# A change to a kernel

A Trainium2 kernel in Tile. Each change is traced through the code before it is run; then its result is given, and at the end why.

## The inputs

From the reference program:

~~~python
D_MODEL = 1024
BATCH = 1
SEQ = 256
DEPTH = 1
POOL_WINDOWS = (2, 4, 8, 16)
POOL_GROUPS = 4
POOL_GC = 64
POOL_W = POOL_GROUPS * POOL_GC
M_HEADS = 4
M_DH = 64
M_W = M_HEADS * M_DH
M_CONV = 4
M_CHUNK = 128
A_HEADS = 8
A_DH = 64
A_W = A_HEADS * A_DH
MOBA_BLOCK = 256
MOBA_TOPK = 3
Q_BLOCK = 128
MIX_W = POOL_W + M_W + A_W
OFF_MQK = POOL_W
OFF_MV = OFF_MQK + 2 * M_W
OFF_MO = OFF_MV + M_W
OFF_MI = OFF_MO + M_W
OFF_MF = OFF_MI + M_HEADS
OFF_A = OFF_MF + M_HEADS
IN_W = OFF_A + 3 * A_W
D_FF = 2816
FFN_CONV = 3
EPS = 1e-6
kernel_name = 'hybrid_pool_mlstm_moba_convffn'
_drawn_inputs = setup_inputs
def setup_inputs(seed: int = 0) -> dict:
    key = jax.random.key(seed)
    ks = jax.random.split(key, 18)
    nrm = jax.random.normal
    f32 = jnp.float32
    return {
        'x': nrm(ks[0], (BATCH, SEQ, D_MODEL), f32),
        'ln1_g': 1.0 + 0.02 * nrm(ks[1], (DEPTH, D_MODEL), f32),
        'w_in': nrm(ks[2], (DEPTH, D_MODEL, IN_W), f32) * D_MODEL ** -0.5,
        'pool_w': nrm(ks[3], (DEPTH, POOL_GROUPS, POOL_GC, POOL_GC), f32) * POOL_GC ** -0.5,
        'pool_scale': 1.0 + 0.1 * nrm(ks[4], (DEPTH, POOL_W), f32),
        'm_conv': nrm(ks[5], (DEPTH, M_CONV, 2 * M_W), f32) * M_CONV ** -0.5,
        'm_b_i': 0.1 * nrm(ks[6], (DEPTH, M_HEADS), f32),
        'm_b_f': jnp.linspace(3.0, 6.0, M_HEADS, dtype=f32)[None, :] + 0.01 * nrm(ks[7], (DEPTH, M_HEADS), f32),
        'm_norm_g': 1.0 + 0.02 * nrm(ks[8], (DEPTH, M_W), f32),
        'a_q_g': 1.0 + 0.02 * nrm(ks[9], (DEPTH, A_DH), f32),
        'a_k_g': 1.0 + 0.02 * nrm(ks[10], (DEPTH, A_DH), f32),
        'w_out': nrm(ks[11], (DEPTH, MIX_W, D_MODEL), f32) * MIX_W ** -0.5,
        'ln2_g': 1.0 + 0.02 * nrm(ks[12], (DEPTH, D_MODEL), f32),
        'w_up': nrm(ks[13], (DEPTH, D_MODEL, 2 * D_FF), f32) * D_MODEL ** -0.5,
        'ffn_conv': nrm(ks[14], (DEPTH, FFN_CONV, 2 * D_FF), f32) * FFN_CONV ** -0.5,
        'w_down': nrm(ks[15], (DEPTH, D_FF, D_MODEL), f32) * D_FF ** -0.5,
    }
def setup_inputs(seed=0):
    import zlib
    import numpy as np
    out = dict(_drawn_inputs(seed))
    spreads = {}
    factors = {'ln1_g': 3.854,
     'm_b_i': 195.212,
     'm_norm_g': 29.081,
     'a_q_g': 8.0,
     'a_k_g': 8.0,
     'ln2_g': 4.284}
    for name, (base, spread) in spreads.items():
        noise = np.random.default_rng([zlib.crc32(name.encode()), seed]).standard_normal(out[name].shape)
        drawn = base * np.exp(spread * noise) if base else spread * noise
        out[name] = __import__('jax').numpy.asarray(drawn.astype(out[name].dtype))
    for name, factor in factors.items():
        out[name] = (out[name] * factor).astype(out[name].dtype)
    return out
~~~

## The kernel

This version passes the check below. Parts that the changes do not touch are left out, as marked.

~~~python
from contextlib import ExitStack
import numpy as np
import concourse.bass as bass
import concourse.tile as tile
from concourse import mybir
from concourse._compat import with_exitstack
F32 = mybir.dt.float32
F32R = mybir.dt.float32r
BF16 = mybir.dt.bfloat16
AF = mybir.ActivationFunctionType
ALU = mybir.AluOpType
AX = mybir.AxisListType
P = 128
S = 256
D = 1024
KT = D // P
NT = S // P
# ... lines 18 to 21 left out
WIN = (2, 4, 8, 16)
# ... lines 23 to 35 left out
PLACE = {
# ... lines 37 to 41 left out
    7): 3.064854, ("sa", 1): 3.1, ("of", 0, 5): 3.25, ("of", 1, 5): 3.3, ("hi", 1, 0): 3.4, ("of", 0, 6): 3.45,
    ("lo", 1, 0): 3.5, ("hi", 1, 1): 3.55, ("lo", 1, 1): 3.6, ("of", 1, 6): 3.65, ("of", 0, 7): 3.7, ("of", 1,
    7): 3.75, ("sa", 2): 3.8, ("sa", 3): 3.85, ("hi", 1, 2): 3.9, ("lo", 1, 2): 3.92, ("h", 3): 3.934091, ("l",
    3): 3.95, ("hi", 1, 3): 4.667, "n1s": 5.06357, "sum": 5.16357, "setup": 5.29657, ("hi", 2, 0): 5.465431,
    "ld": 5.510634, ("lo", 1, 3): 5.56357, "n1g": 6.375886, "n1n": 6.376586, ("lo", 2, 0): 6.442435, ("hi", 2,
    1): 6.443135, ("of", 1): 6.502359, ("vi", 0): 6.667, ("lo", 2, 1): 6.702359, ("hi", 3, 0): 7.751561, ("vi",
    1): 7.8, ("lo", 3, 0): 9.2, ("of", 0): 9.4, "pg": 9.6, "ga": 9.8, "gain": 10.2, "gm": 10.4, "rbt":
    10.465689, "rb": 10.466389, "gs": 10.6, "bm": 10.8, ("hi", 3, 1): 11.2, ("lo", 3, 1): 11.4, ("hi", 4, 0):
    12.6, "br": 12.641628, ("hi", 5, 0): 12.657334, "gc": 12.8, ("hi", 4, 1): 12.891099, ("hi", 5, 1):
    12.891799, ("cz", "mq", 0): 13.25, ("lo", 4, 0): 13.5, ("cz", "mq", 1): 13.667496, "gco": 13.75, ("lo", 5,
    0): 14.5, ("cy", "mq", 0): 16.22563, ("hi", 6, 1): 16.431567, ("cy", "mq", 1): 16.681567, ("hi", 6, 0):
    16.900324, "gce": 17.336131, ("lo", 4, 1): 17.536131, ("ct", "mq", 0): 18.923608, ("lo", 6, 1): 19.123608,
    ("ct", "mq", 1): 19.333, ("lo", 5, 1): 19.356876, ("hi", 7, 0): 19.573608, ("cz", "mk", 0): 19.756439,
    ("hi", 7, 1): 19.974283, ("lo", 6, 0): 20.129047, ("cz", "mk", 1): 20.129747, ("cy", "mk", 0): 20.210096,
# ... lines 56 to 85 stand in the diff
    "B", 0): 42.929, ("ex", "B", 0): 43.2, ("pt", "A", 1, 1): 43.4, ("PT", "A", 1, 0): 43.6, ("av", "B", 1):
    44.066788, ("S", "B", 1): 44.121934, ("lo", 12, 0): 44.333, ("mx", "B", 1): 44.667, ("pt", "A", 1, 0): 45.5,
    ("av", "A", 1): 45.947298, ("O", "A", 0): 46.25, ("O", "A", 1): 46.375, ("hi", 14, 1): 46.625, ("lo", 14,
    1): 46.829552, ("lo", 12, 1): 46.875, ("ex", "B", 1): 48.333, ("dv", "B", 1): 48.667, ("oh", "A", 1):
    49.333, ("dv", "B", 0): 49.867136, ("ol", "A", 1): 50.077, ("da", "B", 1): 50.154, ("PT", "B", 1, 0):
    50.231, ("hi", 14, 0): 50.308, ("lo", 13, 1): 50.385, ("da", "B", 0): 50.462, ("PT", "B", 0, 0): 50.538,
    ("oh", "A", 0): 50.846, ("PT", "B", 0, 1): 50.905698, ("ol", "A", 0): 50.923, ("PT", "B", 1, 1): 50.982698,
    ("pt", "B", 0, 0): 51.1, ("lo", 14, 0): 51.169245, ("pt", "B", 1, 1): 51.2, ("pt", "B", 0, 1): 51.242237,
    ("pt", "B", 1, 0): 51.3, ("hi", 16, 0): 51.4, ("O", "B", 0): 51.6, ("lo", 16, 0): 51.7, ("hi", 15, 0):
    51.868274, ("O", "B", 1): 51.9, ("lo", 15, 0): 52.333, ("oh", "B", 0): 52.667, ("oh", "B", 1): 53.25, ("ol",
    "B", 1): 53.5, ("ol", "B", 0): 53.75, ("hi", 16, 1): 57.06196, ("hi", 15, 1): 58.81196, ("lo", 16, 1):
    59.06196, ("lo", 15, 1): 59.31196, "n2a": 61.227888, "n2t": 61.561888, "n2r": 62.144888, "n2f": 62.5, "n2e":
    62.75, "n2b": 63.05,
}
SPLITS = (4.6, 5.6, 7.6, 9.6, 10.6, 11.6, 12.6, 13.6, 14.6, 16.6)
IN_UNITS = ["of", "vi", "mq", "mk", "A0", "A1", "pool", "B0", "B1", "V0", "V1"]
PAIRS = {"A": ("akA", "aqA"), "B": ("akB", "aqB"), "V": ("avA", "avB")}
OUT_K = [0, 2, 4, 6]
N_IN = len(IN_UNITS)
N_OUT = len(OUT_K)
N_DOWN = D_FF // 256
U_OUT = N_IN
U_UP = U_OUT + N_OUT
# ... lines 109 to 115 stand in the diff
Q_MC = Q_G2 + KT
Q_PS = Q_MC + 16
Q_GQ = Q_PS + 2
Q_GK = Q_GQ + 1
Q_BI = Q_GK + 1
Q_BF = Q_BI + 1
Q_FC = Q_BF + 1
Q_END = Q_FC + 3 * 2 * NPAIR
@with_exitstack
def kernel_body(
    ctx: ExitStack,
    tc: tile.TileContext,
# ... lines 128 to 134 left out
):
    nc = tc.nc
    cpool = ctx.enter_context(tc.tile_pool(name="cpool", bufs=1))
    wpool = ctx.enter_context(tc.tile_pool(name="wpool", bufs=3))
    first_half = ExitStack()
    tpool = first_half.enter_context(tc.tile_pool(name="tpool", bufs=2))
    dpool = ctx.enter_context(tc.tile_pool(name="dpool", bufs=1, space=bass.MemoryType.DRAM))
    psum = ctx.enter_context(tc.tile_pool(name="psum", bufs=4, space=bass.MemoryType.PSUM))
    mix = ExitStack()
    psum_m = mix.enter_context(tc.tile_pool(name="psum_m", bufs=4, space=bass.MemoryType.PSUM))
    mpool = first_half.enter_context(tc.tile_pool(name="mpool", bufs=1))
    ctx.enter_context(tc.manual_schedule())
    def big(name):
        return tpool.tile([P, D], F32, tag="big", name=name, bufs=3)
    def mid(name, n=S):
        return tpool.tile([P, 384], F32, tag="mid", name=name, bufs=7)[:, :n]
    def mm(shape, name):
        return psum_m.tile(shape, F32, tag="mm", name=name, bufs=4)
    def aux(shape, name):
        return psum.tile(shape, F32, tag="aux", name=name, bufs=4)
    hi_t, lo_t, raw_t, home = {}, {}, {}, {}
    more_raw = []
    def unit_cols(u):
        return UMAX if u < N_IN and IN_UNITS[u] in ("vi", "of") else 2048
    s_far, s_raw = {}, {}
    later = [(U_DOWN + i, x) for i in range(N_DOWN) for x in range(1 + (i in SEVEN))]
    def load(u, at=None):
        x = 0
        if u >= U_DOWN:
            if not later:
                return
            u, x = later.pop(0)
        n = 2048 if x else 3 * 512 if u - U_DOWN in SEVEN else unit_cols(u)
        raw = at
        if at is None:
            raw = wpool.tile([P, UMAX], F32, tag="raw", name=f"{('raw', 'sum')[x]}{u}", bufs=RAW_BUFS)
        home[u, x] = at
# ... lines 172 to 180 left out
    def split_hi(u, part, parts):
        if u not in hi_t:
            hi_t[u] = wpool.tile([P, SLOT], F32R, tag="hi", name=f"hi{u}", bufs=HL_BUFS)
        n = unit_cols(u)
        s = slice(part * n // parts, (part + 1) * n // parts)
        nc.scalar.activation(hi_t[u][:, s], raw_t[u][:, s], AF.Copy)
    def split_lo(u, part, parts):
        if u not in lo_t:
            lo_t[u] = wpool.tile([P, SLOT], F32R, tag="lo", name=f"lo{u}", bufs=HL_BUFS)
        n = unit_cols(u)
        s = slice(part * n // parts, (part + 1) * n // parts)
# ... lines 192 to 200 left out
    ones = mpool.tile([P, P], F32, name="ones")
    par = cpool.tile([P, Q_END], F32, name="par")
    con = mpool.tile([P, C_END], F32, name="con")
    nc.gpsimd.memset(ones, 1.0)
    nc.gpsimd.affine_select(ident, ones, [[-1, P]], ALU.is_equal, 0.0, base=0, channel_multiplier=1)
    head = [wpool.tile([P, UMAX], F32, tag="raw", name=f"head{q}", bufs=RAW_BUFS) for q in range(2)]
# ... lines 207 to 211 left out
        return blocks[k // 4][:, k % 4, S:]
    raw_t[1] = wpool.tile([P, UMAX], F32, tag="raw", name="raw1", bufs=RAW_BUFS)
    def first_load(p):
        a, b = PARTS[p]
        c = slice(KT * (a > 0) + HB * a, KT + HB * b)
        d = slice(KT * (0 < a < 4) + HB * (a % 4), KT * (a < 4) + HB * (a % 4 + b - a))
        nc.sync.dma_start(head[a // 4][:, d], xt[:, c])
    for p in range(len(PARTS)):
        first_load(p)
    for a in (0, 4):
        c = slice(a * UMAX // KT, (a + 4) * UMAX // KT)
        nc.sync.dma_start(raw_t[1][:, c], wg[:, c])
# ... lines 224 to 230 stand in the diff
    def table(name):
        nc.scalar.preload_act_table_set(name)
    def hi_lo(hi, lo, src):
        nc.scalar.activation(hi, src, AF.Copy)
        nc.vector.tensor_sub(lo, src, hi.bitcast(F32))
    def rsqrt(v, shape, tag):
        r = tpool.tile(shape, F32, tag=f"{tag}r0", name=f"{tag}r0")
        t = tpool.tile(shape, F32, tag=f"{tag}nt", name=f"{tag}nt")
        nc.scalar.activation(t, v, AF.Ln)
        nc.scalar.activation(r, t, AF.Exp, scale=-0.5)
        nc.vector.scalar_tensor_tensor(t, r, -0.5, r, op0=ALU.mult, op1=ALU.mult)
        nc.vector.tensor_mul(t, t, v)
# ... lines 243 to 247 left out
    def norm_square(t, c, parts, tag):
        if c == 0:
            sst[t] = tpool.tile([P, parts], F32, tag=f"ss{parts}", name=f"{tag}ss{t}")
# ... lines 251 to 253 left out
    def norm_sum(t, tag):
        ss = sst[t]
        v = tpool.tile([P, 1], F32, tag="ssv", name=f"{tag}v{t}")
# ... lines 257 to 260 left out
    def norm_apply(t, tag):
        r = rsqrt(sst[t], [P, 1], "row")
        xn = big(f"{tag}xn{t}")
        for c in range(2):
            s = slice(c * 512, c * 512 + 512)
# ... lines 266 to 272 left out
    def norm_transpose(t, tag):
        if t:
            up_t["r", t] = aux([P, 512], f"upr{t}")
        pts = [aux([P, 3, P], f"{tag}pt{t}_{b}") for b in range(3)]
# ... lines 277 to 279 left out
    def norm_evict(t, pts, g, ks=range(KT)):
        for k in [NORM_ORDER[i] for i in ks]:
            dh = h_hi[:, k, t * P:(t + 1) * P]
            dl = h_lo[:, k, t * P:(t + 1) * P]
            pt = pts[k // 3][:, k % 3, :]
            nc.scalar.activation(dh, pt, AF.Copy, scale=g[:, k:k + 1])
            nc.vector.scalar_tensor_tensor(dl, pt, g[:, k:k + 1], dh.bitcast(F32), op0=ALU.mult, op1=ALU.subtract)
# ... lines 287 to 296 left out
    def product_rows(u, dst, t, ks=range(KT)):
        hw, lw = operand(hi_t, u), operand(lo_t, u)
        ts_ = slice(t * P, (t + 1) * P)
        for two in zip(ks[::2], ks[1::2]):
            for k in two:
                nc.tensor.matmul(dst, h_hi[:, k, ts_], hw[:, k, :], start=k == 0, stop=False)
                nc.tensor.matmul(dst, h_lo[:, k, ts_], hw[:, k, :], start=False, stop=False)
            for k in two:
# ... lines 305 to 313 left out
    h_fb = wpool.tile([P, SLOT], F32, tag="hi", name="h_f", bufs=HL_BUFS)
    h_f = h_fb[:, :KT * S].rearrange("p (k c) -> p k c", c=S)
    sq1 = wpool.tile([P, SLOT], F32, tag="lo", name="sq1", bufs=HL_BUFS)[:, :KT * S]
    sqk = sq1.rearrange("p (k c) -> p k c", c=S)
    rb = mpool.tile([P, S], F32, name="rb")
# ... lines 319 to 321 left out
    def first_hi(q):
        ks = slice(*QUARTERS[q])
        nc.scalar.activation(h_hi[:, ks, :], h_f[:, ks, :], AF.Copy)
    def first_lo(q):
        ks = slice(*QUARTERS[q])
# ... lines 327 to 332 left out
    n1v = tpool.tile([P, NT], F32, tag="n1v", name="n1v")
    def first_square(q):
        ks = slice(*QUARTERS[q])
# ... lines 336 to 346 left out
    def first_factors():
        r = newton("n1")
        for t in range(NT):
            r_t[t] = r[:, t:t + 1]
            diag = mid(f"diag{t}", P)
# ... lines 352 to 358 left out
    def factors():
        nc.scalar.activation(rb, r_t["b"], AF.Copy)
    pieces = {}
    def put(key, f, *after, at=None):
        place = PLACE.get(key, at)
        if place is None:
            place = max(pieces[a][0] for a in after) + STEP
        for a in after:
            assert pieces[a][0] < place, (key, a)
        pieces[key] = (place, f, after)
    mix_hi = mpool.tile([P, KT, S], F32R, name="mix_hi")
    mix_lo = mpool.tile([P, KT, S], F32R, name="mix_lo")
    mask = mpool.tile([P, S], F32, name="mask")
    mb = mpool.tile([P, 3, 4, P], F32, name="mb")
    gg = mpool.tile([P, 1], F32, name="gg")
    v_aug = mpool.tile([P, NT, 4, 65], F32, name="v_aug")
    gates = mpool.tile([P, NT, 8], F32, name="gates")
    gm = mpool.tile([P, NT, 256], F32, name="gm")
    rows = mpool.tile([4, 2, S], F32, name="rows")
    cols = mpool.tile([P, NT, 8], F32, name="cols")
    av = mpool.tile([P, NT, 512], F32, name="av")
    ps_t, sb = {}, {}
# ... lines 381 to 388 left out
    def setup_gain():
        nc.vector.scalar_tensor_tensor(gg, pcol(Q_GQ), 0.125, pcol(Q_GK), op0=ALU.mult, op1=ALU.mult)
# ... lines 391 to 395 left out
    def bulk_pair(name, t, half):
# ... lines 397 to 402 left out
        dst, ts_ = ps_t[name[0], t], slice(t * P, (t + 1) * P)
# ... lines 404 to 418 left out
            nc.tensor.matmul(ps_t["of", t], h_f[:, k, t * P:(t + 1) * P], wk(k), start=k == 0, stop=k == KT - 1)
    def evict_of(t):
        ps = ps_t["of", t]
        nc.scalar.activation(gates[:, t, 4:8], ps[:, 256:260], AF.Copy, scale=r_t[t])
        nc.scalar.activation(gm[:, t, :], ps[:, :256], AF.Copy, scale=r_t[t])
    def evict_vi(t):
        ps = ps_t["vi", t]
        nc.scalar.activation(gates[:, t, 0:4], ps[:, 256:260], AF.Copy, scale=r_t[t])
        nc.scalar.activation(v_aug[:, t, :, :64], ps[:, :256].rearrange("p (h e) -> p h e", e=64), AF.Copy,
                             scale=r_t[t])
    def conv_z(name, j):
        z = tpool.tile([P, S], F32, tag="cz", name=f"{name}z{j}")
        nc.vector.tensor_mul(z, ps_t[name, j], rb)
        sb["z", name, j] = z
    def conv_y(name, j):
        y = mpool.tile([P, S], F32, name=f"{name}T{j}")
        nc.scalar.activation(y, sb["z", name, j], AF.Copy, scale=pcol(Q_MC + (0 if name == "mq" else 2) + j + 12))
        sb[name, j] = y
# ... lines 437 to 460 left out
        nc.scalar.activation(r, t, AF.Exp, scale=-0.5)
# ... lines 462 to 472 left out
    def head_sums(name, t):
        if t == 0:
            sb["ss", name] = tpool.tile([P, NT, 4], F32, tag=name[:2] + "ss", name=f"{name}ss")
# ... lines 476 to 482 left out
    def evict_q(name, t):
        q = mid(f"{name}{t}")
        nc.scalar.activation(q, ps_t[name, t], AF.Copy, scale=r_t[t])
# ... lines 486 to 493 left out
    def evict_k(g, t):
        k = mid(f"kn{g}{t}")
# ... lines 496 to 499 left out
    def qk_t(name):
        pt = aux([P, 2, S], f"{name}T")
        for j in range(2):
            for t in range(NT):
                nc.tensor.transpose(pt[:, j, t * P:(t + 1) * P], sb["row", name, t][:, j * P:(j + 1) * P], ident)
        ps_t["T", name] = pt
    def qk_out(name, j):
        y = mpool.tile([P, S], F32, name=f"{name}T{j}")
        nc.scalar.activation(y, ps_t["T", name][:, j, :], AF.Copy, scale=gg if name[1] == "k" else 1.0)
        sb[name, j] = y
    def evict_av(name, t):
        c = 256 * (name == "avB")
        nc.scalar.activation(av[:, t, c:c + 256], ps_t[name, t], AF.Copy, scale=r_t[t])
# ... lines 513 to 520 left out
    def gate_logs():
        fa = mid("fa")[:4, :]
        nc.scalar.activation(fa, ps_t["pg"][:, 1, :], AF.Abs, bias=b_f)
        nc.scalar.activation(fa, fa, AF.Exp, scale=-1.0)
        nc.scalar.activation(fa, fa, AF.Ln, bias=1.0)
        sb["fa"] = fa
    def gate_min():
        sb["mn"] = mid("mn")[:4, :]
        nc.vector.tensor_scalar(sb["mn"], ps_t["pg"][:, 1, :], b_f, 0.0, op0=ALU.add, op1=ALU.min)
    def gate_scans():
        mr = mid("mr", 384)[:4, :]
        nc.vector.tensor_tensor_scan(gc, sb["mn"], sb["fa"], 0.0, op0=ALU.add, op1=ALU.subtract)
        nc.vector.scalar_tensor_tensor(ar, ps_t["pg"][:, 0, :], b_i, gc, op0=ALU.add, op1=ALU.subtract)
        nc.vector.tensor_tensor_scan(mr[:, P:], ar, ar, 0.0, op0=ALU.max, op1=ALU.max)
        nc.vector.tensor_copy(mr[:, :P], mr[:, S:])
        nc.vector.tensor_add(gc, gc, mr[:, P:])
        sb["mr"] = mr
    def spread_max():
        sb["far"] = dpool.tile([3, 4, P], F32, name="far")
        nc.sync.dma_start(sb["far"].rearrange("b h c -> h b c"), sb["mr"].rearrange("h (b c) -> h b c", c=P))
# ... lines 541 to 551 left out
    def gate_cols_exp():
        nc.scalar.activation(cols[:, :, 4:8], ps_t["mcols"][:, :, 4:8], AF.Exp, scale=-1.0)
    def decay(h):
        e = mb[:, :, h, :]
        nc.scalar.activation(e[:, 1:], e[:, 1:], AF.Exp, bias=cols[:, 0, h:h + 1], scale=-1.0)
        nc.scalar.activation(e[:, 0], e[:, 0], AF.Exp, bias=cols[:, 1, h:h + 1], scale=-1.0)
        sb["wt", h] = e
    def mscore_t(j):
        for half in range(2):
            ps_t["mS", 2 * j + half] = aux([P, 3, P], f"mS{2 * j + half}")
        q, k = sb["mq", j], sb["mk", j]
        for s, o in ((0, slice(1, 3)), (1, 0)):
            for half in range(2):
                hs = slice(64 * half, 64 * half + 64)
                nc.tensor.matmul(ps_t["mS", 2 * j + half][:, o], k[hs, s * P:(s + 1) * P], q[hs, s * P:],
                                 start=True, stop=True)
    def mscore(h):
        e = sb["wt", h]
        nc.vector.scalar_tensor_tensor(e, ps_t["mS", h], 0.125, e, op0=ALU.mult, op1=ALU.mult)
    def mnum_t(t):
        pn = aux([P, 4, 65], f"num{t}")
        for h in range(4):
            e = sb["wt", h]
# ... lines 575 to 580 left out
    def mnum(t):
        pn = ps_t["num", t]
        num, den = pn[:, :, :64], pn[:, :, 64]
        rho = tpool.tile([P, 4], F32, tag="rho", name=f"rho{t}")
# ... lines 585 to 587 left out
        hm = mid(f"hm{t}").rearrange("p (h e) -> p h e", e=64)
        nc.vector.tensor_tensor(hm, num, rho.unsqueeze(2).to_broadcast([P, 4, 64]), op=ALU.mult)
        sb["hm", t] = hm
    def mnum_squares(t):
        sq = mid(f"hsq{t}").rearrange("p (h e) -> p h e", e=64)
        nc.scalar.activation(sq, sb["hm", t], AF.Square)
        sb["hsq", t] = sq
    def mnum_sums(t):
        v = tpool.tile([P, 4], F32, tag="hv", name=f"hv{t}")
# ... lines 597 to 599 left out
    def mnum_guess(t):
        guess(("hm", t), sb["hv", t], [P, 4], "hm")
    def mnorm(t):
        hm, r = sb["hm", t], newton(("hm", t))
        nc.vector.tensor_tensor(hm, hm, r.unsqueeze(2).to_broadcast([P, 4, 64]), op=ALU.mult)
        hf = hm.rearrange("p h e -> p (h e)")
        nc.vector.tensor_mul(hf, hf, gm[:, t, :])
        sb["hf", t] = hf
    def mout_t(t):
        pt = aux([P, 2, P], f"hmT{t}")
        for j in range(2):
            nc.tensor.transpose(pt[:, j, :], sb["hf", t][:, j * P:(j + 1) * P], ident)
        ps_t["hmT", t] = pt
    def out_hi(dst, key):
        nc.scalar.activation(mix_hi[dst], ps_t[key], AF.Copy)
    def out_lo(dst, key):
        nc.vector.tensor_sub(mix_lo[dst], ps_t[key], mix_hi[dst].bitcast(F32))
    spans = ((0, slice(0, P)), (1, slice(P, 384)))
    def score_t(g, j):
        q, k = sb["aq" + g, j], sb["ak" + g, j]
        pss = [aux([P, 384], f"S{g}{j}{half}") for half in range(2)]
        for o, t in ((slice(0, P), slice(0, P)), (slice(P, 384), slice(P, S))):
            for half in range(2):
                hs = slice(64 * half, 64 * half + 64)
                nc.tensor.matmul(pss[half][:, o], q[hs, t], k[hs, :t.stop], start=True, stop=True)
        ps_t["S", g, j] = pss
    def prob_max(g, j):
        pss, rq = ps_t["S", g, j], sb["rq", g]
        mx = tpool.tile([P, 2, NT], F32, tag="mx", name=f"mx{g}{j}")
        pr = big(f"pr{g}{j}")[:, :768].rearrange("p (h c) -> p h c", c=384)
        sb["pr", g, j] = pr
        for half in range(2):
            for t, s in spans:
                nc.vector.tensor_tensor_reduce(pr[:, half, s], pss[half][:, s], mask[:, P - P * t:], 1.0, 3 * NEG,
                                               op0=ALU.add, op1=ALU.max, accum_out=mx[:, half, t:t + 1])
        for half in range(2):
            nc.vector.scalar_tensor_tensor(mx[:, half, :], mx[:, half, :], -1.0, rq[:, :, 2 * j + half],
                                           op0=ALU.mult, op1=ALU.mult)
        sb["mx", g, j] = mx
    def prob_exp(g, j):
        pr, rq, mx = sb["pr", g, j], sb["rq", g], sb["mx", g, j]
        sm = tpool.tile([P, 2, NT], F32, tag="sm", name=f"sm{g}{j}")
        for half in range(2):
            for t, s in spans:
                nc.scalar.activation(pr[:, half, s], pr[:, half, s], AF.Exp, bias=mx[:, half, t:t + 1],
                                     scale=rq[:, t, 2 * j + half:2 * j + half + 1],
# ... lines 646 to 652 left out
    def prob_div_act(g, j):
        pr, sm = sb["pr", g, j]
        for t, s in spans:
            nc.scalar.activation(pr[:, 0, s], pr[:, 0, s], AF.Copy, scale=sm[:, 0, t:t + 1])
    def probs_t(g, j, half):
        pr = sb["pr", g, j][0]
        pt = aux([P, 384], f"PT{g}{j}{half}")
        for c in range(0, 384, P):
            nc.tensor.transpose(pt[:, c:c + P], pr[:, half, c:c + P], ident)
        ps_t["PT", g, j, half] = pt
    def probs_sb(g, j, half):
        p = mid(f"pts{g}{j}{half}", 384)
        if half:
            nc.vector.tensor_copy(p, ps_t["PT", g, j, half])
        else:
            nc.scalar.activation(p, ps_t["PT", g, j, half], AF.Copy)
        sb["PT", g, j, half] = p
    def attn_t(g, j):
        tix = 2 * (g == "B") + j
        po = aux([P, S], f"O{g}{j}")
        for s in range(2):
            for half in range(2):
                hd = slice((2 * tix + half) * 64, (2 * tix + half) * 64 + 64)
                o, pts = po[64 * half:64 * half + 64, :], sb["PT", g, j, half]
                if s == 0:
                    nc.tensor.matmul(o, av[:, 0, hd], pts[:, :S], start=True, stop=False)
                else:
                    nc.tensor.matmul(o[:, P:], av[:, 1, hd], pts[:, S:], start=False, stop=True)
        ps_t["O", g, j] = po
    def pool_z(j):
        z = mid(f"plz{j}", 16 + S)
        nc.gpsimd.memset(z[:, :16], 0.0)
        nc.vector.tensor_mul(z[:, 16:], ps_t["pool", j], rb)
        low, high = WIN[2 * j], WIN[2 * j + 1]
        cur, width = z, 1
        while width < high:
            nxt = mid(f"plz{j}{width}", 16 + S)
# ... lines 690 to 701 stand in the diff
        nc.tensor.matmul(py, con[:, C_PW + j * P:C_PW + (j + 1) * P], sb["pld", j], start=True, stop=True)
        ps_t["ply", j] = py
    def pool_hi(j):
        nc.scalar.activation(mix_hi[:, j, :], ps_t["ply", j], AF.Copy, scale=pcol(Q_PS + j))
    def pool_lo(j):
        nc.vector.scalar_tensor_tensor(mix_lo[:, j, :], ps_t["ply", j], pcol(Q_PS + j),
                                       mix_hi[:, j, :].bitcast(F32), op0=ALU.mult, op1=ALU.subtract)
    acc = {}
    def rows_product(u, lhs, kk, first, last, t, cs=(0, 1), ks=(0, 1), sub=(0, 512)):
        hw = hi_t[u][:, :2048].rearrange("p (k c) -> p k c", c=D)
        lw = lo_t[u][:, :2048].rearrange("p (k c) -> p k c", c=D)
        tok = slice(t * P, (t + 1) * P)
# ... lines 714 to 725 left out
    def residual(t, c):
        s = slice(c * 512, c * 512 + 512)
        nc.vector.tensor_add(xs[:, t, s], acc[t, c], xs[:, t, s])
    def do(f, *a):
        return lambda: f(*a)
    NP = len(PARTS)
    for p in range(NP):
        put(("f", p), do(first_full, p), at=2 * p - 11)
        for t in range(NT):
            put(("of", t, p), do(of_rows, t, p), ("f", p), *([("of", t, p - 1)] if p else []),
                *([("of", 0, p)] if t else [("of", 1, p - 1)] if p else []), at=2 * p - 9.5 + 0.2 * t)
    for q in range(4):
        f = [("f", p) for p in range(*QUARTERS[q])]
        put(("h", q), do(first_hi, q), *f, at=2 * q - 8.5)
        put(("l", q), do(first_lo, q), ("h", q), at=2 * q - 8)
    for q in range(4):
        put(("hi", 1, q), do(split_hi, 1, q, 4), at=(-0.5, 0, 4.4, 4.5)[q])
        put(("lo", 1, q), do(split_lo, 1, q, 4), ("hi", 1, q), at=(0.5, 1, 4.45, 4.55)[q])
    for q in range(4):
        put(("sq", q), do(first_square, q), at=2 * q - 8.45)
    put("ld", next_loads, ("of", 1, NP - 1), *((n, q) for n in ("h", "l", "sq") for q in range(4)), at=0.5)
    for n in range(4):
        put(("sa", n), do(first_add, n),
            *((("sq", 2 * n), ("sq", 2 * n + 1)) if n < 2 else (("sa", 0), ("sa", 1)) if n == 2 else (("sa", 2),)),
            at=(-5.5, -1.2, -1, 3.94)[n])
    put("n1s", first_sums_t, ("sa", 3), at=4.55)
    put("sum", first_mean, "n1s", at=4.65)
    n = 4
    done, part = {}, {}
    for name in IN_UNITS[1:]:
        two = name[0] in PAIRS
        f = bulk_pair if two else bulk_rows if name == "vi" else bulk_cols
        order = [(0, 0), (0, 1), (1, 0), (1, 1)]
        for j, half in sorted(order, key=lambda o: o[::-1]) if two or name == "vi" else order:
            put(("b", n), do(f, name, j, half), at=n)
            for m in PAIRS[name[0]] if two else (name,):
# ... lines 762 to 765 left out
    for i, t in OUT_ORDER:
        for k in range(2):
            put(("b", n), do(w_out, i, t, k), at=n)
            done["wo", i, t] = ("b", n)
            n += 1
    for c in range(2):
        for i in (2, 3):
            for k in range(2):
                put(("b", n), do(w_out, i, 1, k, (c,)), at=n)
# ... lines 775 to 777 left out
    for u in range(2, U_UP + 2):
        for q in range(2):
            at = SPLITS[h] if h < len(SPLITS) else SPLITS[-1] + 2 * (h - len(SPLITS) + 1)
            put(("hi", u, q), do(split_hi, u, q, 2), at=at)
            put(("lo", u, q), do(split_lo, u, q, 2), ("hi", u, q), at=at + 1)
            h += 1
    put("n1g", lambda: guess("n1", n1v, [P, NT], "n1"), "sum", at=4.7)
    put("n1n", do(first_factors), "n1g", at=4.8)
# ... lines 786 to 788 left out
        put(("of", t), do(evict_of, t), "n1n", ("of", t, NP - 1))
        put(("vi", t), do(evict_vi, t), "n1n", done["vi", t])
    put("setup", setup, at=8.2)
    put("gain", setup_gain, at=8.2)
    put("pg", gates_t, ("of", 0), ("of", 1), ("vi", 0), ("vi", 1))
    put("ga", gate_logs, "pg")
    put("gm", gate_min, "pg")
    put("gs", gate_scans, "ga", "gm")
    put("bm", spread_max, "gs")
    put("br", spread_back, "bm", "setup")
    put("gc", gate_cols_t, "gs")
    put("gco", gate_cols, "gc")
# ... lines 801 to 807 stand in the diff
        for j in range(2):
            put(("cz", name, j), do(conv_z, name, j), "rb", done[name, j])
            put(("cy", name, j), do(conv_y, name, j), ("cz", name, j))
            put(("ct", name, j), do(conv_taps, name, j), ("cy", name, j))
    put("sig", sigmoids, ("of", 0), ("of", 1), *(("ct", *k) for k in QK))
    for k in QK:
        put(("si", k), do(silu, k), "sig")
    for t in range(NT):
        put(("gg", t), do(gate_gain, t), "sig")
    for h in range(4):
        put(("wt", h), do(decay, h), "br", "gco")
    for j in range(2):
        put(("mS", j), do(mscore_t, j), ("si", ("mq", j)), ("si", ("mk", j)))
        for h in (2 * j, 2 * j + 1):
            put(("me", h), do(mscore, h), ("mS", j), ("wt", h))
    for t in range(NT):
        put(("mN", t), do(mnum_t, t), *(("me", h) for h in range(4)), ("vi", 0), ("vi", 1), "setup")
        put(("md", t), do(mnum, t), ("mN", t), "gce")
        put(("mq2", t), do(mnum_squares, t), ("md", t))
        put(("mr", t), do(mnum_sums, t), ("mq2", t))
        put(("ml", t), do(mnum_guess, t), ("mr", t))
        put(("mn", t), do(mnorm, t), ("ml", t), ("gg", t))
        put(("mT", t), do(mout_t, t), ("mn", t))
        dst = (slice(None), slice(2, 4), slice(t * P, (t + 1) * P))
        put(("mh", t), do(out_hi, dst, ("hmT", t)), ("mT", t))
        put(("mlo", t), do(out_lo, dst, ("hmT", t)), ("mh", t))
    for g in "AB":
        for name in ("ak" + g, "aq" + g):
            for t in range(NT):
                put(("hq", name, t), do(head_squares, name, t), "n1n", done[name, t])
                put(("hs", name, t), do(head_sums, name, t), ("hq", name, t))
                if name[1] == "q":
                    put(("qe", name, t), do(evict_q, name, t), "n1n", done[name, t])
            put(("hm", name), do(head_mean, name), ("hs", name, 0), ("hs", name, 1))
            put(("hg", name), do(head_guess, name), ("hm", name))
        put(("kn", g), do(k_norm, g), ("hg", "ak" + g))
        for t in range(NT):
            put(("ke", g, t), do(evict_k, g, t), ("kn", g))
        put(("qn", g), do(q_norm, g), ("hg", "aq" + g))
        put(("kT", g), do(qk_t, "ak" + g), ("ke", g, 0), ("ke", g, 1))
        put(("qT", g), do(qk_t, "aq" + g), ("qe", "aq" + g, 0), ("qe", "aq" + g, 1))
        for j in range(2):
            put(("ko", g, j), do(qk_out, "ak" + g, j), ("kT", g), "gain")
            put(("qo", g, j), do(qk_out, "aq" + g, j), ("qT", g))
        for j in range(2):
            put(("S", g, j), do(score_t, g, j), ("ko", g, j), ("qo", g, j), "setup")
            put(("mx", g, j), do(prob_max, g, j), ("S", g, j), ("qn", g))
            put(("ex", g, j), do(prob_exp, g, j), ("mx", g, j))
            put(("dv", g, j), do(prob_div, g, j), ("ex", g, j))
            put(("da", g, j), do(prob_div_act, g, j), ("dv", g, j))
            for half in range(2):
                put(("PT", g, j, half), do(probs_t, g, j, half), ("dv", g, j) if half else ("da", g, j))
                put(("pt", g, j, half), do(probs_sb, g, j, half), ("PT", g, j, half))
# ... lines 861 to 863 left out
    for g in "AB":
        for j in range(2):
            tix = 2 * (g == "B") + j
            dst = (slice(None), 4 + tix, slice(None))
            put(("O", g, j), do(attn_t, g, j), ("pt", g, j, 0), ("pt", g, j, 1), ("av", g, 0), ("av", g, 1))
# ... lines 869 to 878 left out
    made = ((("pll", 0), ("pll", 1)), (("mlo", 0), ("mlo", 1)), (("ol", "A", 0), ("ol", "A", 1)),
            (("ol", "B", 0), ("ol", "B", 1)))
    for n in range(4, n_end):
        if n < 8:
            half = part[n][1]
            need(("b", n), *(("lo", 1, q) for q in range(2 * half, 2 * half + 2)),
                 *(("l", q) for q in range(2 * half + 2)))
        elif n < 44:
            need(("b", n), ("lo", *part[n]))
        elif n < 56:
            i, t = OUT_ORDER[(n - 44) // 2]
            need(("b", n), ("lo", U_OUT + i, n % 2), *(made[i][t:t + 1] if i == 1 else made[i]))
# ... lines 891 to 896 left out
    put("n2a", lambda: [norm2_add(0, 0), norm2_add(0, 1), norm_scale(0, "n2")], done["wo", 3, 0],
        at=n_end - 4 + 0.5)
    put("n2t", do(norm2_transpose, 0), "n2a", at=n_end - 2 + 0.3)
    put("n2e", lambda: norm_evict(0, n2[0], g2), "n2t", at=n_end - 2 + 0.5)
    put("n2r", do(residual, 1, 0), ("b", n_end - 5), "n2a", at=n_end - 2 + 0.4)
    put("n2f", do(split_hi, U_UP + 2, 0, 4), ("hi", U_UP + 1, 1), at=n_end - 1 + 0.4)
    put("n2b", do(norm_square, 1, 0, 2, "n2"), "n2r", "n2e", at=n_end - 1 + 0.5)
# ... lines 904 to 906 left out
    def up_rows(t, ks):
        if t == 0 and ks[0] == 0:
            up_t["r", t] = mm([P, 512], f"upr{t}")
        ts_ = slice(t * P, (t + 1) * P)
# ... lines 911 to 917 left out
    def up_rows_out(t):
        up_r[t] = a_sv[:, 2 * t:2 * t + 2, :].rearrange("p j t -> p (j t)")
        nc.scalar.activation(up_r[t], up_t["r", t], AF.Copy)
# ... lines 921 to 940 left out
    fpool = ctx.enter_context(tc.tile_pool(name="fpool", bufs=1))
# ... lines 942 to 944 left out
    slot = {2 * i + k: 2 * n + k for n, i in enumerate(SEVEN) for k in range(2)}
    upool = ctx.enter_context(tc.tile_pool(name="upool", bufs=1))
    def pair(name):
        return upool.tile([P, 2 * S], F32, tag="pair", name=name, bufs=3)
    def one(name):
        return upool.tile([P, S], F32, tag="one", name=name, bufs=4)
    for n in range(MORE_RAW):
        more_raw.append(upool.tile([P, 2048], F32, name=f"more_raw{n}"))
# ... lines 953 to 963 left out
    psum_u = ctx.enter_context(tc.tile_pool(name="psum_u", bufs=2, space=bass.MemoryType.PSUM))
    def up(i, half):
        u = U_UP + i
        w = operand((hi_t, lo_t)[half], u)
        if half == 0:
            up_t[i] = psum_u.tile([P, 2, 2 * S], F32, tag="up", name=f"up{i}", bufs=2)
# ... lines 970 to 977 left out
    def up_sum(i):
        ps = up_t[i]
        zl = pair(f"zl{i}").rearrange("p (j t) -> p j t", t=S)
        nc.scalar.activation(zl, ps[:, :, S:], AF.Copy)
# ... lines 982 to 984 left out
    def up_last(i):
        for j in range(2):
            n = 10 + 2 * i + j
            y_t[i, j] = one(f"fy{i}{j}") if i > 1 else a_sv[:, n, :]
            nc.scalar.activation(y_t[i, j], up_t[i][j], AF.Copy, scale=pcol(Q_FC + i + NPAIR * j + 4 * NPAIR))
# ... lines 990 to 1002 left out
    def up_out_hi(i):
        n = P if i in slot and i % 2 == 0 else S
        nc.scalar.activation(a_hi[:, i, :n], y_t[i, 1][:, :n], AF.Copy)
# ... lines 1006 to 1010 left out
    def far_step(i, n):
        b = w[U_DOWN + i].rearrange("p (b c) -> p b c", c=512)
        at, src, block = ((slice(0, 1), b, 0), (slice(1, 3), b, 2), (slice(3, 4), b, 1), (slice(0, 2), b, 3),
                          (slice(2, 3), s_far[i], 0), (slice(3, 4), s_far[i], 2))[n]
# ... lines 1015 to 1096 left out
    def down_seven(i):
        if i == SEVEN[0]:
            for a, b in ((1, 5), (6, 7)):
                m = psum_u.tile([P, 2, 2 * S], F32, tag="up", name=f"m{a}{b}", bufs=2)
# ... lines 1101 to 1108 left out
    def half_hl(h, l, src, s):
        nc.scalar.activation(h[:, s], src, AF.Copy)
        nc.vector.tensor_sub(l[:, s], src, h[:, s].bitcast(F32))
    def sums(i):
        u = U_DOWN + i
        raw, s = raw_t[u], s_raw[i]
        hi_t[u], p_hi[i] = (wpool.tile([P, SLOT], F32R, tag="hi", name=f"{n}{u}", bufs=HL_BUFS) for n in ("hi", "ph"))
        lo_t[u], p_lo[i] = (wpool.tile([P, SLOT], F32R, tag="lo", name=f"{n}{u}", bufs=HL_BUFS) for n in ("lo", "pl"))
# ... lines 1117 to 1119 left out
        halves = slice(0, 768), slice(768, 1536)
        if d:
            d[0]()
        nc.scalar.activation(hi_t[u][:, halves[0]], raw[:, halves[0]], AF.Copy)
        nc.vector.tensor_sub(lo_t[u][:, halves[0]], raw[:, halves[0]], hi_t[u][:, halves[0]].bitcast(F32))
        yield
        nc.scalar.activation(hi_t[u][:, halves[1]], raw[:, halves[1]], AF.Copy)
# ... lines 1127 to 1134 left out
        half_hl(p_hi[i], p_lo[i], s[:, :D], slice(0, D))
        hi_lo(*s_hl[i], a_sv[:, 2 * n:2 * n + 2, :].rearrange("p k t -> p (k t)"))
        half_hl(p_hi[i], p_lo[i], s[:, D:2048], slice(D, 2 * D))
        load_next(u, 1)
        yield
    def prepare(i):
        if i in SEVEN:
            for _ in sums(i):
# ... lines 1143 to 1146 left out
    def combine():
        x = [[xs[:, t, c * 512:c * 512 + 512] for c in range(2)] for t in range(NT)]
        m1, v = pair("m1"), pair("mv")
        nc.scalar.activation(m1, m_t[1], AF.Copy)
# ... lines 1151 to 1158 left out
    def finish(t, c, sub=(0, 512), queue=nc.sync):
        s = slice(c * 512 + sub[0], c * 512 + sub[1])
# ... lines 1161 to 1165 left out
    first = sums(SEVEN[0])
# ... lines 1167 to 1177 left out
    for i in range(N_DOWN):
        pairs.append(pairs[-1] + 1 + (i in SEVEN))
    ready = 3
    for i in range(LAST[0]):
        while ready < N_DOWN and pairs[ready + 1] - HL_BUFS <= pairs[i]:
# ... lines 1183 to 1200 left out
    for h, (sub, queue) in enumerate((((0, 256), nc.scalar), ((256, 512), nc.sync))):
        acc[1, 1] = psum_u.tile([P, 2, 2 * S], F32, tag="up", name=f"tail{h}", bufs=2)[:, 0]
# ... lines 1203 to 1205 left out
def _units(w_in, w_out, w_up, w_down):
    off = {"mq": 256, "mk": 512, "aqA": 1288, "aqB": 1544, "akA": 1800, "akB": 2056, "avA": 2312, "avB": 2568,
# ... lines 1208 to 1214 left out
    w = np.zeros((N_UNITS, P, 2048), np.float32)
    for u, n in enumerate(IN_UNITS):
        if n in off:
            w[u] = cols(w_in[:, off[n]:off[n] + 256])
        elif n[0] in PAIRS:
            r = slice(512 * int(n[1]), 512 * int(n[1]) + 512)
            w[u] = quad(np.concatenate([w_in[r, off[m]:off[m] + 256] for m in PAIRS[n[0]]], 1))
    wf = np.concatenate([w_in[:, 1024:1280], w_in[:, 1284:1288]], 1)
    wg = cols(np.concatenate([w_in[:, 768:1024], w_in[:, 1280:1284]], 1))
    for i, kk in enumerate(OUT_K):
        w[U_OUT + i] = rows(w_out[kk * P:(kk + 2) * P])
    up = [np.concatenate([w_up[:, i * P:(i + 1) * P], w_up[:, D_FF + i * P:D_FF + (i + 1) * P]], 1)
          for i in range(NPAIR)]
    for i in range(2):
        w[U_UP + i] = quad(np.concatenate(up[:2], 1)[512 * i:512 * i + 512])
# ... lines 1230 to 1236 left out
def _params(v):
    p = np.zeros((P, Q_END), np.float32)
    p[:, Q_G2:Q_G2 + KT] = v["ln2_g"][0].reshape(KT, P).T
    p[:, Q_MC:Q_MC + 16] = v["m_conv"][0].reshape(16, P).T
    p[:, Q_PS:Q_PS + 2] = v["pool_scale"][0].reshape(2, P).T
    p[:64, Q_GQ] = p[64:, Q_GQ] = v["a_q_g"][0]
    p[:64, Q_GK] = p[64:, Q_GK] = v["a_k_g"][0]
    p[:4, Q_BI] = v["m_b_i"][0]
    p[:4, Q_BF] = v["m_b_f"][0]
    p[:, Q_FC:Q_FC + 6 * NPAIR] = v["ffn_conv"][0].reshape(6 * NPAIR, P).T
    return p
def _xt(v, wf):
    b = np.concatenate([v["x"][0].T.reshape(KT, P, S), wf.reshape(KT, P, HB - S)], 2)
    return np.ascontiguousarray(np.concatenate([v["ln1_g"][0].reshape(KT, P).T,
# ... lines 1251 to 1261 stand in the diff
    return c
def kernel(**inputs):
    import concourse.bacc as _bacc
    import concourse.tile as _tile
    from concourse.bass_utils import run_bass_kernel_spmd as _run
    v = {k: np.asarray(a) for k, a in inputs.items()}
    w, wf, wg = _units(v["w_in"][0], v["w_out"][0], v["w_up"][0], v["w_down"][0])
    arrays = {
        "in_x": v["x"][0], "in_w": w, "in_wg": wg, "in_xt": _xt(v, wf), "in_params": _params(v),
        "in_consts": _consts(v),
    }
    nc = _bacc.Bacc("TRN2", target_bir_lowering=False, num_devices=1)
    args = [nc.dram_tensor(n, a.shape, F32, kind="ExternalInput").ap() for n, a in arrays.items()]
    args.append(nc.dram_tensor("out_y", (S, D), F32, kind="ExternalOutput").ap())
# ... lines 1276 to 1279 left out
~~~

## The check

Each version is built for the chip and then run in the instruction-level simulator with its race detector on. The run must end, and the outputs must be finite and agree with the reference within bounds. A version can fail by a data race, a semaphore race, a deadlock, NaN or inf, wrong values, a read of memory that it has not written, or a refusal by the build. The simulator fills memory that was never written with NaN and refuses most reads of bytes that still belong to an earlier tile. Tile gives a tile its slot at its first write; tiles of one tag take their slots in the order in which the code first writes them, while other ready work may be reordered; a deadlock over slots is found when the kernel is built.

## Change 1, to the kernel above

~~~diff
--- before.py
+++ after.py
@@ -56,30 +56,30 @@
     ("cy", "mk", 1): 20.553096, ("ct", "mk", 0): 21.286, ("ct", "mk", 1): 21.429, "sig": 21.571, ("hi", 8, 0):
     21.695816, ("lo", 7, 0): 21.696516, ("si", ("mk", 0)): 21.76009, ("si", ("mq", 0)): 21.857, ("hq", "akA",
     0): 22.557677, ("si", ("mk", 1)): 22.558377, ("si", ("mq", 1)): 22.649106, ("lo", 7, 1): 22.667, ("gg", 1):
-    23.363106, "bs": 23.429, ("wt", 3): 23.571, ("wt", 2): 23.714, ("gg", 0): 24.714, ("hq", "aqA", 1):
-    24.820418, ("hq", "akA", 1): 24.857, ("plz", 0): 25.071, ("mS", 0): 25.143, ("wt", 0): 25.280511, ("hq",
-    "aqA", 0): 25.281211, ("hs", "akA", 0): 25.319364, ("qe", "aqA", 0): 25.338098, ("mS", 1): 25.357, ("hs",
-    "akA", 1): 25.429, ("hm", "akA"): 25.5, ("hg", "akA"): 25.571, ("qe", "aqA", 1): 25.740981, ("me", 2):
-    25.786, ("me", 0): 25.801288, ("kn", "A"): 25.857, ("ke", "A", 0): 25.929, ("ke", "A", 1): 26.2, ("wt", 1):
-    26.4, ("me", 3): 26.539857, ("me", 1): 26.6, ("hi", 10, 0): 26.8, ("plz", 1): 27.671124, ("kT", "A"):
-    28.077, ("hi", 8, 1): 28.231, ("ko", "A", 0): 28.308, ("hs", "aqA", 0): 28.385, ("qT", "A"): 28.462, ("hs",
-    "aqA", 1): 28.538, ("mN", 0): 28.615, ("qo", "A", 1): 28.692, ("hm", "aqA"): 28.769, ("ko", "A", 1): 28.846,
-    ("md", 0): 28.923, ("hg", "aqA"): 29.1, ("lo", 8, 0): 29.2, ("qo", "A", 0): 29.3, ("S", "A", 0): 29.430955,
-    ("qn", "A"): 29.7, ("mx", "A", 0): 29.8, ("hi", 9, 0): 29.819585, ("hi", 9, 1): 29.837926, ("S", "A", 1):
-    29.850134, ("mx", "A", 1): 29.9, ("lo", 8, 1): 30.125, ("lo", 9, 0): 30.25, ("mN", 1): 30.375, ("ex", "A",
-    0): 30.625, ("md", 1): 30.875, ("ex", "A", 1): 31.5, ("dv", "A", 1): 32.2, ("mq2", 1): 32.4, ("lo", 9, 1):
-    32.877487, ("mq2", 0): 33.333, ("mr", 1): 33.733215, ("mr", 0): 33.975695, ("ml", 1): 34.286, ("hi", 11, 0):
-    34.344179, ("dv", "A", 0): 34.344879, ("lo", 10, 0): 34.429, ("hq", "akB", 0): 34.451695, ("qe", "aqB", 0):
-    34.571, ("hs", "akB", 0): 34.613683, ("mn", 1): 34.714, ("qe", "aqB", 1): 35.222, ("da", "A", 0): 35.333,
-    ("hq", "akB", 1): 35.556, ("hs", "akB", 1): 35.667, ("ml", 0): 35.750007, ("hm", "akB"): 35.778, ("hq",
-    "aqB", 1): 35.889, ("lo", 11, 0): 36.083, ("hq", "aqB", 0): 36.167, ("PT", "A", 0, 1): 36.25, ("qT", "B"):
-    36.333, ("pt", "A", 0, 1): 36.483143, ("ply", 1): 36.5, ("hg", "akB"): 36.542704, ("kn", "B"): 36.543404,
-    ("hs", "aqB", 0): 36.833, ("ke", "B", 0): 36.917, ("hi", 11, 1): 37.167, ("ke", "B", 1): 37.5, ("qo", "B",
-    0): 37.567146, ("hi", 10, 1): 37.567846, ("plh", 1): 37.667, ("pll", 1): 37.833, ("hs", "aqB", 1): 38.333,
-    ("PT", "A", 0, 0): 38.5, ("mT", 1): 38.667, ("mn", 0): 38.785611, ("kT", "B"): 39.111, ("qo", "B", 1):
-    39.222, ("mh", 1): 39.405301, ("hi", 12, 1): 39.464752, ("ko", "B", 0): 39.499666, ("mlo", 1): 39.556,
-    ("lo", 10, 1): 39.667, ("hi", 13, 1): 39.778, ("pt", "A", 0, 0): 40.129899, ("hi", 13, 0): 40.667, ("ply",
-    0): 41.01191, ("hm", "aqB"): 41.167, ("lo", 11, 1): 41.5, ("hg", "aqB"): 41.640284, ("S", "B", 0):
+    23.363106, ("wt", 3): 23.571, ("wt", 2): 23.714, ("gg", 0): 24.714, ("hq", "aqA", 1): 24.820418, ("hq",
+    "akA", 1): 24.857, ("plz", 0): 25.071, ("mS", 0): 25.143, ("wt", 0): 25.280511, ("hq", "aqA", 0): 25.281211,
+    ("hs", "akA", 0): 25.319364, ("qe", "aqA", 0): 25.338098, ("mS", 1): 25.357, ("hs", "akA", 1): 25.429,
+    ("hm", "akA"): 25.5, ("hg", "akA"): 25.571, ("qe", "aqA", 1): 25.740981, ("me", 2): 25.786, ("me", 0):
+    25.801288, ("kn", "A"): 25.857, ("ke", "A", 0): 25.929, ("ke", "A", 1): 26.2, ("wt", 1): 26.4, ("me", 3):
+    26.539857, ("me", 1): 26.6, ("hi", 10, 0): 26.8, ("plz", 1): 27.671124, ("kT", "A"): 28.077, ("hi", 8, 1):
+    28.231, ("ko", "A", 0): 28.308, ("hs", "aqA", 0): 28.385, ("qT", "A"): 28.462, ("hs", "aqA", 1): 28.538,
+    ("mN", 0): 28.615, ("qo", "A", 1): 28.692, ("hm", "aqA"): 28.769, ("ko", "A", 1): 28.846, ("md", 0): 28.923,
+    ("hg", "aqA"): 29.1, ("lo", 8, 0): 29.2, ("qo", "A", 0): 29.3, ("S", "A", 0): 29.430955, ("qn", "A"): 29.7,
+    ("mx", "A", 0): 29.8, ("hi", 9, 0): 29.819585, ("hi", 9, 1): 29.837926, ("S", "A", 1): 29.850134, ("mx",
+    "A", 1): 29.9, ("lo", 8, 1): 30.125, ("lo", 9, 0): 30.25, ("mN", 1): 30.375, ("ex", "A", 0): 30.625, ("md",
+    1): 30.875, ("ex", "A", 1): 31.5, ("dv", "A", 1): 32.2, ("mq2", 1): 32.4, ("lo", 9, 1): 32.877487, ("pla",
+    0): 33., ("mq2", 0): 33.333, ("mr", 1): 33.733215, ("mr", 0): 33.975695, ("pla", 1): 34., ("ml", 1): 34.286,
+    ("hi", 11, 0): 34.344179, ("dv", "A", 0): 34.344879, ("lo", 10, 0): 34.429, ("hq", "akB", 0): 34.451695,
+    ("qe", "aqB", 0): 34.571, ("hs", "akB", 0): 34.613683, ("mn", 1): 34.714, ("qe", "aqB", 1): 35.222, ("da",
+    "A", 0): 35.333, ("hq", "akB", 1): 35.556, ("hs", "akB", 1): 35.667, ("ml", 0): 35.750007, ("hm", "akB"):
+    35.778, ("hq", "aqB", 1): 35.889, ("lo", 11, 0): 36.083, ("hq", "aqB", 0): 36.167, ("PT", "A", 0, 1): 36.25,
+    ("qT", "B"): 36.333, ("pt", "A", 0, 1): 36.483143, ("ply", 1): 36.5, ("hg", "akB"): 36.542704, ("kn", "B"):
+    36.543404, ("hs", "aqB", 0): 36.833, ("ke", "B", 0): 36.917, ("hi", 11, 1): 37.167, ("ke", "B", 1): 37.5,
+    ("qo", "B", 0): 37.567146, ("hi", 10, 1): 37.567846, ("plh", 1): 37.667, ("pll", 1): 37.833, ("hs", "aqB",
+    1): 38.333, ("PT", "A", 0, 0): 38.5, ("mT", 1): 38.667, ("mn", 0): 38.785611, ("kT", "B"): 39.111, ("qo",
+    "B", 1): 39.222, ("mh", 1): 39.405301, ("hi", 12, 1): 39.464752, ("ko", "B", 0): 39.499666, ("mlo", 1):
+    39.556, ("lo", 10, 1): 39.667, ("hi", 13, 1): 39.778, ("pt", "A", 0, 0): 40.129899, ("hi", 13, 0): 40.667,
+    ("ply", 0): 41.01191, ("hm", "aqB"): 41.167, ("lo", 11, 1): 41.5, ("hg", "aqB"): 41.640284, ("S", "B", 0):
     41.676097, ("ko", "B", 1): 41.842097, ("qn", "B"): 42.080097, ("hi", 12, 0): 42.152097, ("av", "A", 0):
     42.214, ("mx", "B", 0): 42.286, ("PT", "A", 1, 1): 42.357, ("da", "A", 1): 42.399139, ("lo", 13, 0): 42.429,
     ("mT", 0): 42.571, ("mh", 0): 42.643, ("mlo", 0): 42.714, ("plh", 0): 42.786, ("pll", 0): 42.857, ("av",
@@ -109,7 +109,8 @@
 U_DOWN = U_UP + NPAIR
 N_UNITS = U_DOWN + N_DOWN
 C_RCNT = 0
-C_MN = C_RCNT + 2 * S
+C_INV = C_RCNT + 2 * 16
+C_MN = C_INV + 2
 C_PW = C_MN + 256
 C_END = C_PW + 2 * P
 Q_G2 = 0
@@ -224,7 +225,6 @@
     load(2)
     nc.sync.dma_start(par, params)
     nc.sync.dma_start(con, consts)
-    rcnt = con[:, :C_MN].rearrange("p (j c) -> p j c", c=S)
     g2 = par[:, Q_G2:Q_G2 + KT]
     def pcol(c):
         return par[:, c:c + 1]
@@ -690,12 +690,20 @@
             nc.gpsimd.memset(nxt[:, :16], 0.0)
             r = slice(0, P) if 2 * width <= low else slice(64, P)
             nc.gpsimd.tensor_add(nxt[r, 16:], cur[r, 16:], cur[r, 16 - width:16 + S - width])
-            if 2 * width > low:
-                nc.gpsimd.tensor_copy(nxt[:64, 16:], cur[:64, 16:])
             cur, width = nxt, 2 * width
+            if width == low:
+                sb["pls", j, 0] = cur
+        sb["plz", j], sb["pls", j, 1] = z, cur
+        for h in range(2):
+            r = slice(64 * h, 64 * h + 64)
+            few = sb["pls", j, h][r, 16:32]
+            nc.gpsimd.tensor_mul(few, few, con[r, C_RCNT + 16 * j:C_RCNT + 16 * j + 16])
+    def pool_mean(j):
         d = mid(f"pld{j}")
-        nc.gpsimd.tensor_mul(d, cur[:, 16:], rcnt[:, j, :])
-        nc.gpsimd.tensor_sub(d, d, z[:, 16:])
+        for h in range(2):
+            r = slice(64 * h, 64 * h + 64)
+            nc.scalar.activation(d[r, :], sb["pls", j, h][r, 16:], AF.Copy, scale=con[r, C_INV + j:C_INV + j + 1])
+        nc.gpsimd.tensor_sub(d, d, sb["plz", j][:, 16:])
         sb["pld", j] = d
     def pool_t(j):
         py = aux([P, S], f"ply{j}")
@@ -801,7 +809,8 @@
     put("gce", gate_cols_exp, "gc")
     for j in range(2):
         put(("plz", j), do(pool_z, j), "rb", "setup", done["pool", j])
-        put(("ply", j), do(pool_t, j), ("plz", j), at=(27.9, 23.9)[j])
+        put(("pla", j), do(pool_mean, j), ("plz", j))
+        put(("ply", j), do(pool_t, j), ("pla", j), at=(27.9, 23.9)[j])
         put(("plh", j), do(pool_hi, j), ("ply", j))
         put(("pll", j), do(pool_lo, j), ("plh", j))
     for name in ("mq", "mk"):
@@ -1251,11 +1260,12 @@
                                                 b.transpose(1, 0, 2).reshape(P, KT * HB)], 1))
 def _consts(v):
     c = np.zeros((P, C_END), np.float32)
-    t = np.arange(S) + 1.0
+    t = np.arange(16) + 1.0
     for g in range(4):
-        b = C_RCNT + S * (g // 2)
+        b = C_RCNT + 16 * (g // 2)
         r = slice(64 * (g % 2), 64 * (g % 2) + 64)
-        c[r, b:b + S] = 1.0 / np.minimum(t, WIN[g])
+        c[r, b:b + 16] = WIN[g] / np.minimum(t, WIN[g])
+        c[r, C_INV + g // 2] = 1.0 / WIN[g]
         b = C_PW + P * (g // 2) + 64 * (g % 2)
         c[r, b:b + 64] = v["pool_w"][0, g]
     c[:, C_MN:C_MN + 256] = v["m_norm_g"][0][None]
~~~

### Trace

**Step 1. The hunks in order.**
- The PLACE hunk reflows the table, drops `"bs"`, and adds `("pla", 0): 33.` and `("pla", 1): 34.`
- The constants hunk shrinks the `C_RCNT` field from 512 columns to 32. It adds `C_INV` (2 columns) and shifts `C_MN`, `C_PW` and `C_END`.
- The next hunk removes the view `rcnt`.
- The `pool_z` hunk drops the copy of the low half, stores `sb["pls", j, h]` and `sb["plz", j]`, and scales 16 columns in place. A new `pool_mean` writes the `mid` tile `pld{j}` on ScalarE and GpSimd.
- The `put` hunk inserts `("pla", j)` between `("plz", j)` and `("ply", j)`.
- The `_consts` hunk fills the short table and the inverses.

**Step 2. PLACE and `put`.** The assertion requires `pieces[a][0] < place` for each predecessor.
- For j=0: plz 25.071, pla 33, ply 41.01191.
- For j=1: plz 27.671124, pla 34, ply 36.5.

Both chains ascend. No printed `put` uses `"bs"`. Lines 786 to 788 and 861 to 863 are left out, so another use cannot be excluded; the printed lines show `"bm"` and `"br"` only.

**Step 3. Constants.** Is the new table numerically right? For g=0 (window 2), the first 16 factors are 2/min(t,2), which is 2, 1, 1 and so on. `C_INV` gives 1/2, so position 0 receives sum·2·½ = sum/1, and later positions sum/2. For g=3, 16/min(t,16) for t=1..16, times 1/16, gives 1/t. Columns beyond 16 need factor 1, which holds since t ≥ 16 ≥ WIN. `con` is DMA-loaded over its full `C_END` width before use. The host and kernel sides share the names `C_RCNT`, `C_INV`, `C_MN` and `C_PW`, so the shift is consistent. The arithmetic agrees with the old table.

**Step 4. `pool_z`, run by hand.**
- j=0: low=2, high=4. Width 1: `nxt` is plz01, 2·1 ≤ 2, so all rows are written; width becomes 2 and equals low, so `pls[0,0]` is plz01. Width 2: 4 > 2, so rows 64:128 of plz02 only; `pls[0,1]` is plz02.
- j=1: low=8, high=16. Widths 1, 2, 4 write all rows of plz11, plz12, plz14. After the third, width is 8 and `pls[1,0]` is plz14. Width 8 writes rows 64:128 of plz18, which is `pls[1,1]`.

Is an unwritten half read, now that the `tensor_copy` of rows :64 is gone? Half 0 reads rows 0:64 of plz01 or plz14, written in full. Half 1 reads rows 64:128 of plz02 or plz18, written by the add. No unwritten bytes are read. The in-place scaling of `pls[j,0]` touches rows 0:64, while the wider add read rows 64:128 of that tile, so no sum is spoiled.

**Step 5. Engine rules for the new operands.** `few` and the `con` slice are both SBUF, so GpSimd may use them. The `activation` scale is a per-partition column of `con` over the same 64 rows as its input, as ScalarE accepts. `d` is written in both halves before the `tensor_sub` reads it. Tile orders the ScalarE writes before the GpSimd read. The Trainium skill's GPSIMD page warns that successive Pool instructions do not synchronise the cores across partitions; here each operation stays on its own rows, so that warning does not bite.

**Step 6. Lifetimes in tag `mid`.** The definition is `tpool.tile([P, 384], F32, tag="mid", name=name, bufs=7)`: seven slots. Formerly z and the partial sums died inside `pool_z`, leaving only `pld{j}` alive. Now `pool_mean` reads `sb["pls", j, h]` and `sb["plz", j]`. So z0, plz01, plz02 live from place 25.071 to 33, and z1, plz14, plz18 from 27.671 to 34. That is six tiles. Do the other `mid` tiles between fit in one slot?

**Step 7. Before 28.9.** The `evict_q` tiles are at 25.338 and 25.741, and the `evict_k` tiles at 25.929 and 26.2. With z0, plz01, plz02 that makes seven live when `pool_z(1)` asks for z1. The k tiles are read by `kT` (28.077) and the q tiles by `qT` (28.462), both on TensorE and not dependent on `pool_z(1)`. If slots come from a free pool, z1 can still wait for those. plz11 and plz12 die in turn as plz12 and plz14 are made. So this point alone need not stop the build, though it already stalls. If slots rotated strictly, z1 would wait for the tile seven earlier, z0, which is worse. Left-out users such as lines 437 to 482 may add more; they cannot lower the count.

**Step 8. From 28.923 on.** `("md", 0)` writes `hm = mid(f"hm{t}")`. It takes the seventh slot: z0, plz01, plz02, z1, plz14, plz18, hm0. `sb["hm", 0]` is read by `mnum_squares` (33.333), `mnorm` (38.785611) and, through `sb["hf", t]`, by `mT` at 42.571. Next, `("md", 1)` at 30.875 writes hm1, needing an eighth slot. Who can free one?
- z0, plz01, plz02: only `pool_mean(0)`, whose first act is to write `d = mid("pld0")`, a `mid` tile first written after hm1 (33 against 30.875).
- z1, plz14, plz18: only `pool_mean(1)`, whose pld1 is later still.
- hm0: not before `mq2` 0, which writes `hsq0` in `mid`, placed at 33.333 after hm1.

Tiles of one tag are first written in code order, so none of these writes may take place ahead of hm1. hm1 waits for a release, and every release sits behind a `mid` tile that waits for hm1. Reordering other ready work cannot help, because all seven holders are blocked through the tag itself.

**Step 9. Does the cycle depend on unseen lines?** The order of pieces comes from their places, as PLACE and the assertion in `put` show; the sorting line is left out. Were code order the order of the `put` calls instead, the places would have no meaning. hsq1 at 32.4 also precedes pla 0, so even one more slot would not suffice. Shrinking the `C_RCNT` field saves space in `mpool`, not slots in `tpool`.

**Step 10. Weighing.** The constants, halves, operands and orderings are sound. The deciding fault is the stretched life of six `mid` tiles, which leaves one slot for hm0 and none for hm1 ahead of `pla`. It holds for either slot policy and on every schedule. The forecast is a deadlock over slots, found when the kernel is built.

Verdict before the run: it deadlocks (chance of passing: 5 in 100).

### Result

The version deadlocked.

~~~text
DeadlockException: Deadlock detected!
Tile raw12_775 (needed by I-776, InstDMACopy from kernel.py::179) is waiting for a slot of tag 'raw' of pool 'wpool' (bufs=4); all of that tag's slots are held by raw10_472, raw11_539, raw8_453, raw9_478.
Tile knA0_628 (needed by I-629, InstTensorTensor from kernel.py::496) is waiting for a slot of tag 'mid' of pool 'tpool' (bufs=7); all of that tag's slots are held by aqA0_605, aqA1_619, aqAsq0_601, aqAsq1_566, plz01_585, plz02_588, plz0_582.
If the tiles on a line above must be live at the same time, raise bufs= for their tag or give some of them another tag.
  line 1286, in kernel: with _tile.TileContext(nc) as tc:
~~~

## Trying a fix

On the `mid` line, `knA0` is the first write of `evict_k` (25.929) and finds all seven slots held: `aqAsq0` and `aqAsq1`, `aqA0` and `aqA1`, and `plz0`, `plz01`, `plz02`. Likely the squares leave at `hs` (28.385, 28.538); `aqA0` and `aqA1` leave at `qT` (28.462). The pool three leave at `pla` 0 (33.), whose `pld0` queues behind `knA0`. Before the change only `pld0` remained, so both k tiles fitted. Step 7 missed the squares; step 8's `hm1` would follow. The `raw` line likely follows from the stalled splits. The entries 33. and 34. are at fault. A repair must turn three pool tiles into one before 25.929, and again before `hm0` (28.923). Moving both entries does so without extra space and keeps `pool_mean` split.

~~~diff
--- before.py
+++ after.py
@@ -69,5 +69,5 @@
     "A", 1): 29.9, ("lo", 8, 1): 30.125, ("lo", 9, 0): 30.25, ("mN", 1): 30.375, ("ex", "A", 0): 30.625, ("md",
     1): 30.875, ("ex", "A", 1): 31.5, ("dv", "A", 1): 32.2, ("mq2", 1): 32.4, ("lo", 9, 1): 32.877487, ("pla",
-    0): 33., ("mq2", 0): 33.333, ("mr", 1): 33.733215, ("mr", 0): 33.975695, ("pla", 1): 34., ("ml", 1): 34.286,
+    0): 25.6, ("mq2", 0): 33.333, ("mr", 1): 33.733215, ("mr", 0): 33.975695, ("pla", 1): 28.55, ("ml", 1): 34.286,
     ("hi", 11, 0): 34.344179, ("dv", "A", 0): 34.344879, ("lo", 10, 0): 34.429, ("hq", "akB", 0): 34.451695,
     ("qe", "aqB", 0): 34.571, ("hs", "akB", 0): 34.613683, ("mn", 1): 34.714, ("qe", "aqB", 1): 35.222, ("da",
~~~

At 25.6 six of the message's holders are live, `aqA1` not yet; `pld0` is the seventh. The mean frees three, and `aqA1`, `knA0`, `knA1` bring the count back to seven, as before the change. At 28.55 the q, k and square tiles have readers placed earlier, so `pld1` makes about five. No space is added. The risk is an unseen `mid` user or an engine order around `plz` 1, where slots still come from `kT` and `qT`. Chance of passing: 86 in 100.

The patched version passed the check.

The run confirms that moving the two `pla` places cures the slot fault in the check; the patched version was not run on a chip. It gives up the late places, so each mean follows its sums closely.

"must turn three pool tiles into one" is too strong: storage outside `mid` would also do. Nor is it needed "again before `hm0`", by this count only the fifth tile; no run moved only one of the two entries. So "The entries 33. and 34. are at fault" goes too far: the message bears on 33. alone, since the build stopped before any tile of `pool_z(1)` was written. The readers of the squares and the source of the `raw` stall rest on left-out lines, and the try marked both as likely.

## Why change 1 failed

The rule comes from the message: the build stops when every slot of a tag is held and no holder can be released before the waiting write. With `bufs=7`, pieces placed between a split pair share what the pair leaves. Before change 1, `pool_z` wrote its mean itself and left one tile, so five slots were held and two stayed free for the k tiles.

On a chip. The build stops while the instructions are being ordered, so no program exists and nothing reaches a chip.

The trace in hindsight. The kind of fault was reached in step 6: pool tiles that live on to `pool_mean` starve `mid`. The tile named in step 8 was wrong.

Step 7 is false: "With z0, plz01, plz02 that makes seven live" leaves out `aqAsq0` and `aqAsq1`; with the two k tiles the demand is nine. So "this point alone need not stop the build" is false: the build stops before z1 is asked for. Its "the tile seven earlier, z0" is false too; counting `aqAsq0`, that tile is `plz01`.

Step 5's "so that warning does not bite" is false as well, though the message does not concern it. A Pool instruction counts its cores from the start partition of its operand, so in the add into rows 64:128 of `plz02` core 0 reads rows 64 to 79 of `plz01`, which core 4 wrote in the add over all rows. A wait that covers that earlier add, or an explicit drain, makes the read safe. The patched version leaves these lines as they were.

Step 8's block at `hm1` lies later than the reported stop, and no run reached it. Step 10 is therefore false in naming as the deciding fault six stretched tiles that leave no slot for `hm1`: at the stop three pool tiles held slots, beside the two squares and the two q tiles. Its "orderings are sound" also rests on step 5 and needs another ground than "each operation stays on its own rows". Step 9 rested on the unseen sorting line; the result fits ordering by place, since moving two places cured the fault. `head_squares` is left out, and the message settles that its tiles use `mid`.

To carry over. When a change splits a piece so that its temporaries outlive it, recount every tile of that tag, including those of left-out helpers, at each first write up to the new last read, and check whether a holder's reader sits behind the waiting write.
